# A change to a kernel

A Trainium2 kernel in Tile for eight cores. Each change is traced through the code before it is run; then its result is given, and at the end why.

## The inputs

From the reference program:

~~~python
D_MODEL = 2048
BATCH = 1
SEQ = 512
DEPTH = 1
D_CONV = D_MODEL // 2
CONV_WIDTH = 31
D_POOL = D_MODEL // 2
POOL_WINDOWS = (2, 4, 8, 16)
N_POOL_GROUPS = len(POOL_WINDOWS)
POOL_GROUP_DIM = D_POOL // N_POOL_GROUPS
N_BRANCHES = 2
D_IN_PROJ = 2 * D_CONV + D_POOL + N_BRANCHES * D_MODEL
D_FF = 5632
FFN_CONV_WIDTH = 3
PLE_DIM = 256
EPS = 1e-6
kernel_name = "hybrid_conformer_pool_gated_block"
_drawn_inputs = setup_float32
def setup_float32(seed: int = 0) -> dict:
    key = jax.random.key(0)
    ks = jax.random.split(key, 32)
    nrm = lambda k, shape, scale: jax.random.normal(k, shape, jnp.float32) * scale
    gain = lambda k, n: 1.0 + 0.01 * jax.random.normal(k, (n,), jnp.float32)
    return {
        "x": nrm(ks[0], (BATCH, SEQ, D_MODEL), 1.0),
        "p": nrm(ks[1], (DEPTH, BATCH, SEQ, PLE_DIM), 1.0),
        "mix_pre_g": gain(ks[2], D_MODEL),
        "w_in": nrm(ks[3], (D_MODEL, D_IN_PROJ), D_MODEL ** -0.5),
        "conv_a_w": nrm(ks[4], (CONV_WIDTH, D_CONV), CONV_WIDTH ** -0.5),
        "conv_a_b": nrm(ks[5], (D_CONV,), 0.01),
        "ln_a_g": gain(ks[6], D_CONV),
        "ln_a_b": nrm(ks[7], (D_CONV,), 0.01),
        "w_a_out": nrm(ks[8], (D_CONV, D_MODEL), D_CONV ** -0.5),
        "pool_w": nrm(ks[9], (N_POOL_GROUPS, POOL_GROUP_DIM, POOL_GROUP_DIM), POOL_GROUP_DIM ** -0.5),
        "pool_scale": 1.0 + 0.1 * jax.random.normal(ks[10], (D_POOL,), jnp.float32),
        "w_b_out": nrm(ks[11], (D_POOL, D_MODEL), D_POOL ** -0.5),
        "w_o": nrm(ks[12], (D_MODEL, D_MODEL), D_MODEL ** -0.5),
        "mix_post_g": gain(ks[13], D_MODEL),
        "ffn_pre_g": gain(ks[14], D_MODEL),
        "w_up": nrm(ks[15], (D_MODEL, 2 * D_FF), D_MODEL ** -0.5),
        "conv_f_w": nrm(ks[16], (FFN_CONV_WIDTH, 2 * D_FF), FFN_CONV_WIDTH ** -0.5),
        "conv_f_b": nrm(ks[17], (2 * D_FF,), 0.01),
        "w_down": nrm(ks[18], (D_FF, D_MODEL), D_FF ** -0.5),
        "ffn_post_g": gain(ks[19], D_MODEL),
        "w_ple": nrm(ks[20], (PLE_DIM, D_MODEL), PLE_DIM ** -0.5),
        "w_ple_gate": nrm(ks[21], (D_MODEL, D_MODEL), D_MODEL ** -0.5),
        "ple_post_g": gain(ks[22], D_MODEL),
    }
def setup_float32(seed=0):
    import zlib
    import numpy as np
    out = dict(_drawn_inputs(seed))
    spreads = {}
    factors = {'mix_pre_g': 6.708,
     'conv_a_b': 23.226,
     'ln_a_g': 46.657,
     'ln_a_b': 49.544,
     'mix_post_g': 30.668,
     'ffn_pre_g': 36.441,
     'conv_f_b': 37.076,
     'ffn_post_g': 173.955,
     'ple_post_g': 200.0}
    for name, (base, spread) in spreads.items():
        noise = np.random.default_rng([zlib.crc32(name.encode()), seed]).standard_normal(out[name].shape)
        drawn = base * np.exp(spread * noise) if base else spread * noise
        out[name] = __import__('jax').numpy.asarray(drawn.astype(out[name].dtype))
    for name, factor in factors.items():
        out[name] = (out[name] * factor).astype(out[name].dtype)
    return out
def setup_inputs():
    return {k: jnp.asarray(v).astype(jnp.bfloat16) for k, v in setup_float32(0).items()}
~~~

## The kernel

This version passes the check below.

~~~python
from concourse import bass, mybir
from concourse.masks import make_identity
G8 = [list(range(8))]
BF = mybir.dt.bfloat16
F32 = mybir.dt.float32
F16 = mybir.dt.float16
I32 = mybir.dt.int32
ALU = mybir.AluOpType
AF = mybir.ActivationFunctionType
AX = mybir.AxisListType
EPS = 1e-6
KB = 1024
ALL = ("core_a", "core_b", "hbm")
def input_shard_spec():
    return {
        "conv_a_w": (None, ALL),
        "conv_a_b": (ALL,),
        "ln_a_g": (ALL,),
        "ln_a_b": (ALL,),
        "w_a_out": (None, ALL),
        "w_b_out": (None, ALL),
        "w_o": (ALL, None),
        "w_down": (ALL, None),
    }
def kernel(tc, ins, outs):
    nc = tc.nc
    out = outs[0][0]
    x = ins["x"][0]
    pin = ins["p"][0, 0]
    ds = bass.ds
    pid = nc.sync.partition_id()
    pid_v = nc.vector.partition_id()
    from contextlib import ExitStack
    es = ExitStack()
    cst = es.enter_context(tc.sbuf_pool(name="cst", bufs=1))
    ar = es.enter_context(tc.sbuf_pool(name="arena", bufs=1))
    agp = es.enter_context(tc.sbuf_pool(name="agp", bufs=1))
    wk = es.enter_context(tc.sbuf_pool(name="wk", bufs=2))
    psm = es.enter_context(tc.psum_pool(name="psm", bufs=5))
    pst = es.enter_context(tc.psum_pool(name="pst", bufs=2))
    pss = es.enter_context(tc.psum_pool(name="pss", bufs=1))
    def at(name, shape, off, dt=BF, **kw):
        return ar.tile(shape, dt, name=name, offset=int(off * KB), **kw)
    xt = at("xt", [128, 4, 2048], 0)
    hT = at("hT", [128, 16, 512], 16, F16)
    win_ag = at("win_ag", [128, 16, 128], 32)
    win_av = at("win_av", [128, 16, 128], 36)
    win_b = at("win_b", [128, 16, 128], 40)
    win_ga = at("win_ga", [128, 16, 256], 44)
    win_gb = at("win_gb", [128, 16, 256], 52)
    diag = at("diag", [128, 31, 128], 60)
    poolw = at("poolw", [128, 8, 256], 68)
    wb = at("wb", [128, 8, 256], 72)
    pwT = at("pwT", [128, 8, 256], 76)
    wa = at("wa", [128, 8, 256], 124)
    Wp = at("Wp", [128, 8, 256], 128)
    wo = at("wo", [128, 2, 2048], 132)
    sgt = at("sgt", [128, 4, 512], 140, F16)
    for m in range(4):
        nc.sync.dma_start(out=xt[:, m, :], in_=x[m * 128:(m + 1) * 128, :])
    w_in = ins["w_in"]
    def win_load(t, base, wd):
        nc.sync.dma_start(out=t[:], in_=w_in[:, ds(pid * wd + base, wd)].rearrange("(j p) c -> p j c", p=128))
    prmA = cst.tile([16, 128], BF, name="prmA")
    prmB = cst.tile([102, 128], BF, name="prmB")
    nc.scalar.dma_start(out=prmA[:], in_=ins["mix_pre_g"].rearrange("(r c) -> r c", c=128))
    win_load(win_ag, 1024, 128)
    win_load(win_av, 0, 128)
    win_load(win_b, 2048, 128)
    nc.scalar.dma_start(out=prmB[0:16, :], in_=ins["ffn_pre_g"].rearrange("(r c) -> r c", c=128))
    nc.scalar.dma_start(out=prmB[16:47, :], in_=ins["conv_a_w"][:, :])
    nc.scalar.dma_start(out=prmB[47:48, :], in_=ins["ln_a_g"][:].unsqueeze(0))
    nc.scalar.dma_start(out=prmB[48:49, :], in_=ins["ln_a_b"][:].unsqueeze(0))
    nc.scalar.dma_start(out=prmB[49:57, :], in_=ins["pool_scale"].rearrange("(r c) -> r c", c=128))
    cab = cst.tile([128, 128], BF, name="cab")
    nc.scalar.dma_start(out=cab[:], in_=ins["conv_a_b"][:].partition_broadcast(128))
    win_load(win_ga, 3072, 256)
    win_load(win_gb, 5120, 256)
    cfw = ins["conv_f_w"]
    cfb = ins["conv_f_b"]
    for k in range(3):
        for s in range(2):
            nc.sync.dma_start(
                out=prmB[57 + k * 10 + s * 5:57 + k * 10 + s * 5 + 5, :],
                in_=cfw[k, ds(pid * 704 + s * 5632, 640)].rearrange("(r c) -> r c", c=128))
            nc.sync.dma_start(
                out=prmB[97 + k:98 + k, s * 64:(s + 1) * 64],
                in_=cfw[k, ds(pid * 704 + (s * 5632 + 640), 64)].unsqueeze(0))
    for s in range(2):
        nc.sync.dma_start(
            out=prmB[87 + s * 5:92 + s * 5, :],
            in_=cfb[ds(pid * 704 + s * 5632, 640)].rearrange("(r c) -> r c", c=128))
        nc.sync.dma_start(
            out=prmB[100:101, s * 64:(s + 1) * 64],
            in_=cfb[ds(pid * 704 + (s * 5632 + 640), 64)].unsqueeze(0))
    nc.sync.dma_start(out=poolw[:], in_=ins["pool_w"].rearrange("g (h p) d -> p (g h) d", p=128))
    nc.sync.dma_start(out=wb[:], in_=ins["w_b_out"].rearrange("(j p) c -> p j c", p=128))
    nc.sync.dma_start(out=wa[:], in_=ins["w_a_out"].rearrange("(j p) c -> p j c", p=128))
    nc.sync.dma_start(out=wo[:], in_=ins["w_o"].rearrange("(j p) c -> p j c", p=128))
    xo, pot, gb_ = [], [], []
    for h in range(2):
        t = cst.tile([128, 512], BF, name=f"xo{h}")
        for q in range(4):
            nc.sync.dma_start(out=t[q * 32:(q + 1) * 32, :], in_=x[ds(pid * 32 + h * 256, 32), q * 512:(q + 1) * 512])
        xo.append(t)
        t = cst.tile([32, 256], BF, name=f"po{h}")
        nc.sync.dma_start(out=t[:], in_=pin[ds(pid * 32 + h * 256, 32), :])
        pot.append(t)
    for nm in ("mix_post_g", "ffn_post_g", "ple_post_g"):
        t = cst.tile([128, 512], BF, name=nm)
        for q in range(4):
            nc.sync.dma_start(out=t[q * 32:(q + 1) * 32, :], in_=ins[nm][q * 512:(q + 1) * 512].partition_broadcast(32))
        gb_.append(t)
    identf = cst.tile([128, 128], F32, name="identf")
    make_identity(nc, identf[:])
    ident = cst.tile([128, 128], BF, name="ident")
    nc.vector.tensor_copy(ident[:], identf[:])
    ident16 = cst.tile([128, 128], F16, name="ident16")
    nc.vector.tensor_copy(ident16[:], identf[:])
    sel = cst.tile([128, 2, 32], BF, name="sel")
    nc.gpsimd.memset(sel[:], 0.0)
    base16 = cst.tile([128, 16], F32, name="base16")
    nc.vector.reduce_sum(base16[:], identf[:].rearrange("p (r a) -> p a r", a=16), axis=AX.X)
    for m in range(2):
        nc.vector.tensor_copy(sel[:, m, m * 16:(m + 1) * 16], base16[:])
    base32 = cst.tile([128, 32], F32, name="base32")
    nc.vector.reduce_sum(base32[:], identf[:].rearrange("p (q t) -> p t q", t=32), axis=AX.X)
    comb = cst.tile([128, 4, 32], F32, name="comb")
    nc.vector.tensor_copy(comb[:], base32[:].unsqueeze(1).to_broadcast([128, 4, 32]))
    onesf = cst.tile([128, 128], F32, name="onesf")
    nc.gpsimd.memset(onesf[:], 1.0)
    ctab = cst.tile([128, 8, 4], F32, name="ctab")
    etab = cst.tile([128, 8, 16], F32, name="etab")
    nc.gpsimd.memset(ctab[:], 0.0)
    nc.gpsimd.memset(etab[:], 1.0)
    for g in range(4):
        w = 2 ** (g + 1)
        nc.gpsimd.memset(ctab[:, 2 * g:2 * g + 2, g:g + 1], 1.0 / w)
        for t in range(w - 1):
            nc.gpsimd.memset(etab[:, 2 * g:2 * g + 2, t:t + 1], float(w) / (t + 1))
    cj = cst.tile([128, 4], F32, name="cj")
    ej = cst.tile([128, 16], F32, name="ej")
    nc.vector.tensor_copy(cj[:], ctab[:].rearrange("p a b -> p (a b)")[:, ds(pid_v * 4, 4)])
    nc.vector.tensor_copy(ej[:], etab[:].rearrange("p a b -> p (a b)")[:, ds(pid_v * 16, 16)])
    def rsqrt_of(src, n, scale, tag):
        ms = wk.tile([128, n], F32, name="ms" + tag)
        nc.vector.tensor_scalar(ms[:], src, scale, EPS, ALU.mult, ALU.add)
        hi = wk.tile([128, n], I32, name="hi" + tag)
        nc.vector.tensor_scalar(hi[:], ms[:].bitcast(I32), 1, None, ALU.logical_shift_right)
        yi = wk.tile([128, n], I32, name="yi" + tag)
        nc.vector.tensor_scalar(yi[:], hi[:], -1.0, 1597463007.0, ALU.mult, ALU.add)
        y = yi[:].bitcast(F32)
        for it in range(2):
            t = wk.tile([128, n], F32, name=f"nt{it}" + tag)
            if n == 1:
                nc.vector.scalar_tensor_tensor(t[:], y, ms[:], y, ALU.mult, ALU.mult)
            else:
                nc.vector.tensor_tensor(t[:], y, y, ALU.mult)
                nc.vector.tensor_tensor(t[:], t[:], ms[:], ALU.mult)
            nc.vector.tensor_scalar(t[:], t[:], -0.5, 1.5, ALU.mult, ALU.add)
            y2 = wk.tile([128, n], F32, name=f"ny{it}" + tag)
            nc.vector.tensor_tensor(y2[:], y, t[:], ALU.mult)
            y = y2[:]
        return y
    pA = pst.tile([128, 16], BF, name="tp")
    nc.tensor.transpose(pA[:], prmA[:], ident[0:16, 0:16])
    gT = cst.tile([128, 16], F32, name="gT")
    nc.vector.tensor_copy(gT[:], pA[:])
    junk = at("junk", [128, 2048], 80)
    ssx = cst.tile([128, 4], F32, name="ssx")
    for m in range(4):
        for e in range(2):
            tp = pst.tile([128, 8, 128], BF, name="tp")
            for i in range(8):
                j = e * 8 + i
                nc.tensor.transpose(tp[:, i, :], xt[:, m, j * 128:(j + 1) * 128], ident[:])
            nc.vector.tensor_tensor(
                hT[:, e * 8:(e + 1) * 8, m * 128:(m + 1) * 128], tp[:],
                gT[:, e * 8:(e + 1) * 8].unsqueeze(2).to_broadcast([128, 8, 128]), ALU.mult)
        nc.scalar.activation(junk[:], xt[:, m, :], AF.Square, accum_out=ssx[:, m:m + 1])
    rx = rsqrt_of(ssx[:], 4, 1.0 / 2048, "x")
    rdiag = at("rdiag", [128, 4, 128], 84, F32)
    for m in range(4):
        nc.vector.tensor_scalar(rdiag[:, m, :], identf[:], rx[:, m:m + 1], None, ALU.mult)
    pB = pst.tile([128, 101], BF, name="tp")
    nc.tensor.transpose(pB[:], prmB[0:101, :], ident[0:101, 0:101])
    prm = cst.tile([128, 101], F32, name="prm")
    nc.vector.tensor_copy(prm[:], pB[:])
    g2T = prm[:, 0:16]
    for k in range(31):
        nc.gpsimd.tensor_scalar(diag[:, k, :], identf[:], prm[:, 16 + k:17 + k], None, ALU.mult)
    def proj(wt, c0):
        ps = psm.tile([128, 512], F32, name="mm")
        for k in range(16):
            nc.tensor.matmul(ps[:], wt[:, k, c0:c0 + 128], hT[:, k, :], start=(k == 0), stop=(k == 15))
        return ps
    ps_g = proj(win_ag, 0)
    prb = pss.tile([128, 512], F32, name="st")
    for m in range(4):
        nc.tensor.matmul(prb[:, m * 128:(m + 1) * 128], onesf[:], rdiag[:, m, :], start=True, stop=True)
    rb = at("rb", [128, 512], 104, F32)
    nc.vector.tensor_copy(rb[:], prb[:])
    tg = wk.tile([128, 512], F32, name="f2k", bufs=3)
    nc.vector.tensor_tensor(tg[:], ps_g[:], rb[:], ALU.mult)
    sg = at("sg", [128, 512], 100, F16)
    nc.scalar.activation(sg[:], tg[:], AF.Sigmoid)
    ps_v = proj(win_av, 0)
    tv = at("tv", [128, 512], 102, F16)
    nc.vector.tensor_tensor(tv[:], ps_v[:], rb[:], ALU.mult)
    abuf = at("abuf", [128, 544], 106, F16)
    nc.gpsimd.memset(abuf[:, 0:30], 0.0)
    nc.vector.tensor_tensor(abuf[:, 30:542], tv[:], sg[:], ALU.mult)
    ps_b = proj(win_b, 0)
    pc = psm.tile([128, 4, 128], F32, name="mm")
    for m in range(4):
        for k in range(31):
            nc.tensor.matmul(pc[:, m, :], abuf[:, m * 128 + k:m * 128 + k + 128], diag[:, k, :], start=(k == 0), stop=(k == 30))
    ac = at("ac", [128, 4, 128], 108, F32)
    nc.vector.tensor_tensor(ac[:], pc[:], cab[:].unsqueeze(1).to_broadcast([128, 4, 128]), ALU.add)
    stl = cst.tile([128, 8], F32, name="stl")
    nc.vector.reduce_sum(stl[:, 0:4], ac[:], axis=AX.X)
    for m in range(4):
        junk2 = wk.tile([128, 512], BF, name="junk2", bufs=1)
        nc.scalar.activation(junk2[:, 0:128], ac[:, m, :], AF.Square, accum_out=stl[:, 4 + m:5 + m])
    sta = cst.tile([128, 8, 8], F32, name="sta")
    def allgather(dst, src):
        with tc.collective(replica_groups=G8, shared_outs=[dst], sems=1) as cc:
            (recv,) = cc.sems
            inc = cc.remote_dma_broadcast_einops(dst, src, remote_sem=recv, repeat="R p f -> S p R f")
            cc.wait_inc(recv, inc, acquire=[dst])
    allgather(sta[:], stl[:])
    ub = at("ub", [128, 528], 86, F32)
    nc.gpsimd.memset(ub[:, 0:16], 0.0)
    nc.vector.tensor_tensor(ub[:, 16:528], ps_b[:], rb[:], ALU.mult)
    M = at("M", [128, 512], 93.5, F32)
    sbuf2 = [at(f"s{i}", [128, 528], 88.5 + 2.5 * i, F32) for i in range(2)]
    for t in sbuf2:
        nc.gpsimd.memset(t[:, 0:16], 0.0)
    prev = ub
    for g in range(4):
        sh = 2 ** g
        s = sbuf2[g % 2]
        nc.vector.tensor_tensor(s[:, 16:528], prev[:, 16:528], prev[:, 16 - sh:528 - sh], ALU.add)
        if g == 0:
            nc.vector.tensor_scalar(M[:], s[:, 16:528], cj[:, 0:1], None, ALU.mult)
        else:
            nc.vector.scalar_tensor_tensor(M[:], s[:, 16:528], cj[:, g:g + 1], M[:], ALU.mult, ALU.add)
        prev = s
    nc.vector.tensor_tensor(M[:, 0:16], M[:, 0:16], ej[:], ALU.mult)
    pld = at("pld", [128, 512], 111, F16)
    nc.vector.tensor_tensor(pld[:], M[:], ub[:, 16:528], ALU.subtract)
    pall = agp.tile([128, 8, 512], F16, name="pall", offset=0)
    allgather(pall[:], pld[:])
    for i in range(4):
        ps = proj(win_ga if i < 2 else win_gb, (i % 2) * 128)
        tg = wk.tile([128, 512], F32, name="f2k", bufs=3)
        nc.vector.tensor_tensor(tg[:], ps[:], rb[:], ALU.mult)
        nc.scalar.activation(sgt[:, i, :], tg[:], AF.Sigmoid)
    for g in range(4):
        for dh in range(2):
            tp = pst.tile([128, 2, 128], BF, name="tp")
            for ch in range(2):
                nc.tensor.transpose(tp[:, ch, :], poolw[:, g * 2 + ch, dh * 128:(dh + 1) * 128], ident[:])
            i = g * 2 + dh
            nc.scalar.activation(pwT[:, i, :], tp[:].rearrange("p a b -> p (a b)"), AF.Copy, scale=prm[:, 49 + i:50 + i])
    for g in range(4):
        for ch in range(2):
            ps = psm.tile([128, 256], F32, name="mm")
            for dh in range(2):
                nc.tensor.matmul(ps[:], pwT[:, g * 2 + dh, ch * 128:(ch + 1) * 128], wb[:, g * 2 + dh, :], start=(dh == 0), stop=(dh == 1))
            nc.vector.tensor_copy(Wp[:, g * 2 + ch, :], ps[:])
    sm = cst.tile([128, 8], F32, name="sm")
    nc.vector.reduce_sum(sm[:], sta[:].rearrange("p r s -> p s r"), axis=AX.X)
    mu = cst.tile([128, 4], F32, name="mu")
    nc.vector.tensor_scalar(mu[:], sm[:, 0:4], 1.0 / 1024, None, ALU.mult)
    mu2 = cst.tile([128, 4], F32, name="mu2")
    nc.vector.tensor_tensor(mu2[:], mu[:], mu[:], ALU.mult)
    var = cst.tile([128, 4], F32, name="var")
    nc.vector.scalar_tensor_tensor(var[:], sm[:, 4:8], 1.0 / 1024, mu2[:], ALU.mult, ALU.subtract)
    nc.vector.tensor_scalar(var[:], var[:], 0.0, None, ALU.max)
    rl = rsqrt_of(var[:], 4, 1.0, "l")
    zt = at("zt", [128, 4, 128], 110, F16)
    tpz = pst.tile([128, 4, 128], F16, name="tp")
    for m in range(4):
        nc.vector.tensor_scalar(zt[:, m, :], ac[:, m, :], mu[:, m:m + 1], rl[:, m:m + 1], ALU.subtract, ALU.mult)
        nc.tensor.transpose(tpz[:, m, :], zt[:, m, :], ident16[:])
    lng, lnb = prm[:, 47:48], prm[:, 48:49]
    salu = at("salu", [128, 512], 112, F16)
    for h in range(2):
        zz = tpz[:, h * 2:(h + 1) * 2, :].rearrange("p a b -> p (a b)")
        sz = wk.tile([128, 256], F16, name="b1k", bufs=5)
        nc.scalar.activation(sz[:], zz, AF.Sigmoid, bias=lnb, scale=lng)
        hz = wk.tile([128, 256], F16, name="b1k", bufs=5)
        nc.vector.tensor_scalar(hz[:], zz, lng, lnb, ALU.mult, ALU.add)
        nc.vector.tensor_tensor(salu[:, h * 256:(h + 1) * 256], hz[:], sz[:], ALU.mult)
    sall = []
    for h in range(2):
        t = agp.tile([128, 8, 256], F16, name=f"sall{h}", offset=(8 + 4 * h) * KB)
        allgather(t[:], salu[:, h * 256:(h + 1) * 256])
        sall.append(t)
    w_up = ins["w_up"]
    wup = []
    for kq in range(4):
        t = ar.tile([128, 4, 1408], BF, name=f"wup{kq}", offset=kq * 11264)
        for s in range(2):
            nc.sync.dma_start(
                out=t[:, :, s * 704:(s + 1) * 704],
                in_=w_up[kq * 512:(kq + 1) * 512, ds(pid * 704 + s * 5632, 704)].rearrange("(j p) c -> p j c", p=128))
        wup.append(t)
    wpg = []
    for k in range(16):
        t = at(f"wpg{k}", [128, 2048], 80 + 4 * k)
        wpg.append(t)
    for k in range(11):
        nc.sync.dma_start(out=wpg[k][:], in_=ins["w_ple_gate"][k * 128:(k + 1) * 128, :])
    def alltoall(dst, src):
        with tc.collective(replica_groups=G8, shared_outs=[dst], sems=1) as cc:
            (recv,) = cc.sems
            inc = cc.remote_dma_broadcast_einops(dst, src, remote_sem=recv, rearrange="R (S a) m f -> S (R a) m f")
            cc.wait_inc(recv, inc, acquire=[dst])
    flip = [0]
    def evac(dst, src):
        flip[0] ^= 1
        if flip[0]:
            nc.vector.tensor_copy(dst, src)
        else:
            nc.scalar.copy(dst, src)
    rcv_o = []
    for h in range(2):
        hs = slice(h * 256, (h + 1) * 256)
        mT = wk.tile([128, 2, 256], F16, name="b1k", bufs=5)
        pyb = psm.tile([128, 2, 256], F32, name="mm")
        for nt in range(2):
            for r in range(8):
                nc.tensor.matmul(pyb[:, nt, :], Wp[:, r, nt * 128:(nt + 1) * 128], pall[:, r, hs], start=(r == 0), stop=(r == 7))
        t2 = wk.tile([128, 2, 256], F16, name="b1k", bufs=5)
        nc.vector.tensor_tensor(t2[:], pyb[:], sgt[:, 2:4, hs], ALU.mult)
        pya = psm.tile([128, 2, 256], F32, name="mm")
        for nt in range(2):
            for r in range(8):
                nc.tensor.matmul(pya[:, nt, :], wa[:, r, nt * 128:(nt + 1) * 128], sall[h][:, r, :], start=(r == 0), stop=(r == 7))
        t1 = wk.tile([128, 2, 256], F16, name="b1k", bufs=5)
        nc.vector.tensor_tensor(t1[:], pya[:], sgt[:, 0:2, hs], ALU.mult)
        for nt in range(2):
            nc.vector.tensor_tensor(
                mT[:, nt, :].rearrange("p (m s a) -> p s m a", m=2, s=8),
                t1[:, nt, :].rearrange("p (s m a) -> p s m a", m=2, s=8),
                t2[:, nt, :].rearrange("p (s m a) -> p s m a", m=2, s=8), ALU.add)
        big = at(f"bigo{h}", [128, 2, 2048], 44 + 8 * h, F16)
        for m in range(2):
            for ch in range(4):
                ps = psm.tile([128, 512], F32, name="mm")
                for k in range(2):
                    nc.tensor.matmul(ps[:], mT[:, k, m * 128:(m + 1) * 128], wo[:, k, ch * 512:(ch + 1) * 512], start=(k == 0), stop=(k == 1))
                evac(big[:, m, ch * 512:(ch + 1) * 512], ps[:])
        rc = at(f"rcvo{h}", [128, 2, 2048], 60 + 8 * h, F16)
        alltoall(rc[:], big[:])
        rcv_o.append(rc)
    for k in range(11, 16):
        nc.sync.dma_start(out=wpg[k][:], in_=ins["w_ple_gate"][k * 128:(k + 1) * 128, :])
    def reduce8(rc):
        po = psm.tile([128, 512], F32, name="mm")
        for m in range(2):
            for q in range(4):
                nc.tensor.matmul(po[q * 32:(q + 1) * 32, :], sel[:, m, :], rc[:, m, q * 512:(q + 1) * 512],
                                 start=(m == 0), stop=(m == 1), tile_position=(0, q * 32))
        return po
    def row_rstd(src, tag):
        ss = wk.tile([128, 1], F32, name="ss")
        jk = wk.tile([128, 512], BF, name="junk2", bufs=1)
        nc.scalar.activation(jk[:], src, AF.Square, accum_out=ss[:])
        pt = pss.tile([128, 1], F32, name="st")
        nc.tensor.matmul(pt[:], comb[:].rearrange("p q t -> p (q t)"), ss[:], start=True, stop=True)
        return rsqrt_of(pt[:], 1, 1.0 / 2048, "n")
    x1 = []
    h2a = []
    for h in range(2):
        po = reduce8(rcv_o[h])
        r = row_rstd(po[:], "o")
        t = wk.tile([128, 512], F32, name="f2k", bufs=3)
        nc.vector.scalar_tensor_tensor(t[:], po[:], r, gb_[0][:], ALU.mult, ALU.mult)
        xx = cst.tile([128, 512], F32, name=f"x1_{h}")
        nc.vector.tensor_tensor(xx[:], t[:], xo[h][:], ALU.add)
        x1.append(xx)
        r2 = row_rstd(xx[:], "h")
        hh = wk.tile([128, 512], F16, name="b1k", bufs=5)
        nc.vector.tensor_scalar(hh[:], xx[:], r2, None, ALU.mult)
        tp = pst.tile([128, 4, 4, 32], F16, name="tp")
        for b in range(4):
            nc.tensor.transpose(tp[:, b].rearrange("p q t -> p (q t)"), hh[:, b * 128:(b + 1) * 128], ident16[:])
        hm = wk.tile([128, 4, 4, 32], F16, name="b1k", bufs=5)
        nc.vector.tensor_tensor(hm[:], tp[:], g2T.rearrange("p (q b) -> p b q", b=4).unsqueeze(3).to_broadcast([128, 4, 4, 32]), ALU.mult)
        t = agp.tile([128, 8, 512], F16, name=f"h2a{h}", offset=8 * h * KB)
        allgather(t[:], hm[:].rearrange("p b q t -> p (b q t)"))
        h2a.append(t)
    wd = at("wd", [128, 6, 2048], 44)
    nc.sync.dma_start(out=wd[:, 0:3, :], in_=ins["w_down"][0:384, :].rearrange("(j p) c -> p j c", p=128))
    nc.sync.dma_start(out=wd[:, 3:5, :], in_=ins["w_down"][384:640, :].rearrange("(j p) c -> p j c", p=128))
    nc.sync.dma_start(out=wd[0:64, 5, :], in_=ins["w_down"][640:704, :])
    halo = cst.tile([128, 11, 2], F32, name="halo")
    acts = []
    for h in range(2):
        act = at(f"act{h}", [128, 6, 256], 68 + 4 * h)
        hv = h2a[h][:].rearrange("p r (b q t) -> p r b q t", b=4, q=4)
        for i, j in enumerate([0, 5, 1, 6, 2, 7, 3, 8, 4, 9, 10]):
            ps = psm.tile([128, 512], F32, name="mm")
            if h == 0:
                nc.vector.memset(ps[:, 0:2], 0.0)
            else:
                nc.vector.tensor_copy(ps[:, 0:2], halo[:, j, :])
            for k in range(16):
                wt = wup[k // 4][:, k % 4, :]
                rhs = hv[:, :, k % 4, k // 4, :]
                if j < 10:
                    c0 = j * 128 if j < 5 else 704 + (j - 5) * 128
                    nc.tensor.matmul(ps[:, 2:258], wt[:, c0:c0 + 128], rhs, start=(k == 0), stop=(k == 15))
                else:
                    for s in range(2):
                        c0 = 640 + 704 * s
                        nc.tensor.matmul(ps[64 * s:64 * s + 64, 2:258], wt[:, c0:c0 + 64], rhs, start=(k == 0), stop=(k == 15), tile_position=(0, 64 * s))
            if h == 0:
                nc.vector.tensor_copy(halo[:, j, :], ps[:, 256:258])
            if j < 10:
                cw = [prm[:, 57 + k * 10 + j:58 + k * 10 + j] for k in range(3)]
                cb = prm[:, 87 + j:88 + j]
            else:
                cw = [prm[:, 97 + k:98 + k] for k in range(3)]
                cb = prm[:, 100:101]
            c3 = wk.tile([128, 256], F32, name="c3", bufs=4)
            nc.scalar.activation(c3[:], ps[:, 2:258], AF.Identity, bias=cb, scale=cw[2])
            nc.vector.scalar_tensor_tensor(c3[:], ps[:, 1:257], cw[1], c3[:], ALU.mult, ALU.add)
            nc.vector.scalar_tensor_tensor(c3[:], ps[:, 0:256], cw[0], c3[:], ALU.mult, ALU.add)
            if j < 5:
                gl = wk.tile([128, 256], F32, name="gl")
                nc.scalar.activation(gl[:], c3[:], AF.Gelu_apprx_tanh)
            elif j < 10:
                nc.vector.tensor_tensor(
                    act[:, j - 5, :].rearrange("p (m s a) -> p s m a", m=2, s=8),
                    gl[:].rearrange("p (s m a) -> p s m a", m=2, s=8),
                    c3[:].rearrange("p (s m a) -> p s m a", m=2, s=8), ALU.mult)
            else:
                gl = wk.tile([128, 256], F32, name="gl")
                nc.scalar.activation(gl[0:64, :], c3[0:64, :], AF.Gelu_apprx_tanh)
                nc.vector.tensor_tensor(
                    act[0:64, 5, :].rearrange("p (m s a) -> p s m a", m=2, s=8),
                    gl[0:64, :].rearrange("p (s m a) -> p s m a", m=2, s=8),
                    c3[64:128, :].rearrange("p (s m a) -> p s m a", m=2, s=8), ALU.mult)
        acts.append(act)
    wple = at("wple", [128, 2, 2048], 32)
    nc.sync.dma_start(out=wple[:], in_=ins["w_ple"].rearrange("(j p) c -> p j c", p=128))
    rcv_f = []
    for h in range(2):
        big = at(f"bigf{h}", [128, 2, 2048], 8 * h)
        for m in range(2):
            for ch in range(4):
                ps = psm.tile([128, 512], F32, name="mm")
                for k in range(6):
                    kp = 128 if k < 5 else 64
                    nc.tensor.matmul(ps[:], acts[h][0:kp, k, m * 128:(m + 1) * 128], wd[0:kp, k, ch * 512:(ch + 1) * 512], start=(k == 0), stop=(k == 5))
                evac(big[:, m, ch * 512:(ch + 1) * 512], ps[:])
        rc = at(f"rcvf{h}", [128, 2, 2048], 16 + 8 * h)
        alltoall(rc[:], big[:])
        rcv_f.append(rc)
    for h in range(2):
        pf = reduce8(rcv_f[h])
        r = row_rstd(pf[:], "f")
        t = wk.tile([128, 512], F32, name="f2k", bufs=3)
        nc.vector.scalar_tensor_tensor(t[:], pf[:], r, gb_[1][:], ALU.mult, ALU.mult)
        x2b = wk.tile([128, 512], F16, name="b1k", bufs=5)
        nc.vector.tensor_tensor(x2b[:], t[:], x1[h][:], ALU.add)
        nc.vector.tensor_tensor(x1[h][:], t[:], x1[h][:], ALU.add)
        tp = pst.tile([128, 4, 128], F16, name="tp")
        for b in range(4):
            nc.tensor.transpose(tp[:, b, :], x2b[:, b * 128:(b + 1) * 128], ident16[:])
        x2T = wk.tile([128, 4, 4, 32], F16, name="b1k", bufs=5)
        nc.vector.tensor_copy(x2T[:].rearrange("p b q t -> p b (q t)"), tp[:])
        tpp = pst.tile([128, 2, 32], BF, name="tp")
        for k in range(2):
            nc.tensor.transpose(tpp[:, k, :], pot[h][:, k * 128:(k + 1) * 128], ident[0:32, 0:32])
        pT = wk.tile([128, 2, 32], BF, name="pT")
        nc.vector.tensor_copy(pT[:], tpp[:])
        pp = psm.tile([128, 512], F32, name="mm")
        for k in range(2):
            for q in range(4):
                nc.tensor.matmul(pp[q * 32:(q + 1) * 32, :], pT[:, k, :], wple[:, k, q * 512:(q + 1) * 512], start=(k == 0), stop=(k == 1), tile_position=(0, q * 32))
        pe = psm.tile([128, 512], F32, name="mm")
        for k in range(16):
            for q in range(4):
                nc.tensor.matmul(pe[q * 32:(q + 1) * 32, :], x2T[:, k % 4, k // 4, :], wpg[k][:, q * 512:(q + 1) * 512], start=(k == 0), stop=(k == 15), tile_position=(0, q * 32))
        sp = wk.tile([128, 512], F32, name="f2k", bufs=3)
        nc.scalar.activation(sp[:], pe[:], AF.Sigmoid)
        e = wk.tile([128, 512], F32, name="f2k", bufs=3)
        nc.vector.tensor_tensor(e[:], pp[:], sp[:], ALU.mult)
        r = row_rstd(e[:], "e")
        t = wk.tile([128, 512], F32, name="f2k", bufs=3)
        nc.vector.scalar_tensor_tensor(t[:], e[:], r, gb_[2][:], ALU.mult, ALU.mult)
        fo = wk.tile([128, 512], BF, name="b1k", bufs=5)
        nc.vector.tensor_tensor(fo[:], t[:], x1[h][:], ALU.add)
        ev = agp.tile([128, 8, 512], BF, name=f"ev{h}", offset=8 * h * KB)
        allgather(ev[:], fo[:])
        for q in range(4):
            eng = nc.sync if q % 2 else nc.scalar
            eng.dma_start(
                out=out[h * 256:(h + 1) * 256, q * 512:(q + 1) * 512].rearrange("(r t) f -> t r f", t=32),
                in_=ev[q * 32:(q + 1) * 32, :, :])
    es.close()
~~~

## The check

Each version is built for the chip and then run in the instruction-level simulator with its race detector on. The run must end, and the outputs must be finite and agree with the reference within bounds. A version can fail by a data race, a semaphore race, a deadlock, NaN or inf, wrong values, a read of memory that it has not written, or a refusal by the build. The simulator fills memory that was never written with NaN and refuses most reads of bytes that still belong to an earlier tile. Tile gives a tile its slot at its first write; tiles of one tag take their slots in the order in which the code first writes them, while other ready work may be reordered; a deadlock over slots is found when the kernel is built.

## Change 1, to the kernel above

~~~diff
--- before.py
+++ after.py
@@ -42,29 +42,34 @@
     def at(name, shape, off, dt=BF, **kw):
         return ar.tile(shape, dt, name=name, offset=int(off * KB), **kw)
     xt = at("xt", [128, 4, 2048], 0)
-    hT = at("hT", [128, 16, 512], 16, F16)
-    win_ag = at("win_ag", [128, 16, 128], 32)
-    win_av = at("win_av", [128, 16, 128], 36)
-    win_b = at("win_b", [128, 16, 128], 40)
-    win_ga = at("win_ga", [128, 16, 256], 44)
-    win_gb = at("win_gb", [128, 16, 256], 52)
-    diag = at("diag", [128, 31, 128], 60)
-    poolw = at("poolw", [128, 8, 256], 68)
-    wb = at("wb", [128, 8, 256], 72)
-    pwT = at("pwT", [128, 8, 256], 76)
-    wa = at("wa", [128, 8, 256], 124)
-    Wp = at("Wp", [128, 8, 256], 128)
-    wo = at("wo", [128, 2, 2048], 132)
-    sgt = at("sgt", [128, 4, 512], 140, F16)
-    for m in range(4):
-        nc.sync.dma_start(out=xt[:, m, :], in_=x[m * 128:(m + 1) * 128, :])
+    hT = at("hT", [128, 16, 512], 50, F16)
+    win_ag = at("win_ag", [128, 16, 128], 16)
+    win_av = at("win_av", [128, 16, 128], 20)
+    win_b = at("win_b", [128, 16, 128], 24)
+    win_ga = at("win_ga", [128, 16, 256], 66)
+    win_gb = at("win_gb", [128, 16, 256], 74)
+    diag = at("diag", [128, 31, 128], 82)
+    poolw = at("poolw", [128, 8, 256], 90)
+    wb = at("wb", [128, 8, 256], 94)
+    pwT = at("pwT", [128, 8, 256], 98)
+    wa = at("wa", [128, 8, 256], 126)
+    Wp = at("Wp", [128, 8, 256], 130)
+    wo = at("wo", [128, 2, 2048], 134)
+    sgt = at("sgt", [128, 2, 4, 256], 142, F16)
     w_in = ins["w_in"]
     def win_load(t, base, wd):
         nc.sync.dma_start(out=t[:], in_=w_in[:, ds(pid * wd + base, wd)].rearrange("(j p) c -> p j c", p=128))
     prmA = cst.tile([16, 128], BF, name="prmA")
-    prmB = cst.tile([102, 128], BF, name="prmB")
+    prmB = cst.tile([57, 128], BF, name="prmB")
+    prmC = cst.tile([44, 128], BF, name="prmC")
+    def x_load(m):
+        nc.sync.dma_start(out=xt[:, m, :], in_=x[m * 128:(m + 1) * 128, :])
     nc.scalar.dma_start(out=prmA[:], in_=ins["mix_pre_g"].rearrange("(r c) -> r c", c=128))
+    x_load(0)
+    x_load(1)
     win_load(win_ag, 1024, 128)
+    x_load(2)
+    x_load(3)
     win_load(win_av, 0, 128)
     win_load(win_b, 2048, 128)
     nc.scalar.dma_start(out=prmB[0:16, :], in_=ins["ffn_pre_g"].rearrange("(r c) -> r c", c=128))
@@ -76,27 +81,27 @@
     nc.scalar.dma_start(out=cab[:], in_=ins["conv_a_b"][:].partition_broadcast(128))
     win_load(win_ga, 3072, 256)
     win_load(win_gb, 5120, 256)
+    nc.sync.dma_start(out=poolw[:], in_=ins["pool_w"].rearrange("g (h p) d -> p (g h) d", p=128))
+    nc.sync.dma_start(out=wb[:], in_=ins["w_b_out"].rearrange("(j p) c -> p j c", p=128))
+    nc.sync.dma_start(out=wa[:], in_=ins["w_a_out"].rearrange("(j p) c -> p j c", p=128))
+    nc.sync.dma_start(out=wo[:], in_=ins["w_o"].rearrange("(j p) c -> p j c", p=128))
     cfw = ins["conv_f_w"]
     cfb = ins["conv_f_b"]
     for k in range(3):
         for s in range(2):
             nc.sync.dma_start(
-                out=prmB[57 + k * 10 + s * 5:57 + k * 10 + s * 5 + 5, :],
+                out=prmC[k * 10 + s * 5:k * 10 + s * 5 + 5, :],
                 in_=cfw[k, ds(pid * 704 + s * 5632, 640)].rearrange("(r c) -> r c", c=128))
             nc.sync.dma_start(
-                out=prmB[97 + k:98 + k, s * 64:(s + 1) * 64],
+                out=prmC[40 + k:41 + k, s * 64:(s + 1) * 64],
                 in_=cfw[k, ds(pid * 704 + (s * 5632 + 640), 64)].unsqueeze(0))
     for s in range(2):
         nc.sync.dma_start(
-            out=prmB[87 + s * 5:92 + s * 5, :],
+            out=prmC[30 + s * 5:35 + s * 5, :],
             in_=cfb[ds(pid * 704 + s * 5632, 640)].rearrange("(r c) -> r c", c=128))
         nc.sync.dma_start(
-            out=prmB[100:101, s * 64:(s + 1) * 64],
+            out=prmC[43:44, s * 64:(s + 1) * 64],
             in_=cfb[ds(pid * 704 + (s * 5632 + 640), 64)].unsqueeze(0))
-    nc.sync.dma_start(out=poolw[:], in_=ins["pool_w"].rearrange("g (h p) d -> p (g h) d", p=128))
-    nc.sync.dma_start(out=wb[:], in_=ins["w_b_out"].rearrange("(j p) c -> p j c", p=128))
-    nc.sync.dma_start(out=wa[:], in_=ins["w_a_out"].rearrange("(j p) c -> p j c", p=128))
-    nc.sync.dma_start(out=wo[:], in_=ins["w_o"].rearrange("(j p) c -> p j c", p=128))
     xo, pot, gb_ = [], [], []
     for h in range(2):
         t = cst.tile([128, 512], BF, name=f"xo{h}")
@@ -111,6 +116,16 @@
         for q in range(4):
             nc.sync.dma_start(out=t[q * 32:(q + 1) * 32, :], in_=ins[nm][q * 512:(q + 1) * 512].partition_broadcast(32))
         gb_.append(t)
+    w_up = ins["w_up"]
+    wup = [ar.tile([128, 4, 1408], BF, name=f"wup{kq}", offset=o * KB) for kq, o in enumerate((0, 16, 28, 39))]
+    def wup_load(kq):
+        r = []
+        for s in range(2):
+            r.append(nc.sync.dma_start(
+                out=wup[kq][:, :, s * 704:(s + 1) * 704],
+                in_=w_up[kq * 512:(kq + 1) * 512, ds(pid * 704 + s * 5632, 704)].rearrange("(j p) c -> p j c", p=128)))
+        return r
+    wup_load(2)
     identf = cst.tile([128, 128], F32, name="identf")
     make_identity(nc, identf[:])
     ident = cst.tile([128, 128], BF, name="ident")
@@ -166,7 +181,7 @@
     nc.tensor.transpose(pA[:], prmA[:], ident[0:16, 0:16])
     gT = cst.tile([128, 16], F32, name="gT")
     nc.vector.tensor_copy(gT[:], pA[:])
-    junk = at("junk", [128, 2048], 80)
+    junk = at("junk", [128, 2048], 102)
     ssx = cst.tile([128, 4], F32, name="ssx")
     for m in range(4):
         for e in range(2):
@@ -174,40 +189,47 @@
             for i in range(8):
                 j = e * 8 + i
                 nc.tensor.transpose(tp[:, i, :], xt[:, m, j * 128:(j + 1) * 128], ident[:])
+            hs = slice(m * 128, (m + 1) * 128)
+            nv = 8 if e == 0 else 4
             nc.vector.tensor_tensor(
-                hT[:, e * 8:(e + 1) * 8, m * 128:(m + 1) * 128], tp[:],
-                gT[:, e * 8:(e + 1) * 8].unsqueeze(2).to_broadcast([128, 8, 128]), ALU.mult)
+                hT[:, e * 8:e * 8 + nv, hs], tp[:, 0:nv, :],
+                gT[:, e * 8:e * 8 + nv].unsqueeze(2).to_broadcast([128, nv, 128]), ALU.mult)
+            for i in range(nv, 8):
+                nc.scalar.activation(hT[:, e * 8 + i, hs], tp[:, i, :], AF.Copy, scale=gT[:, e * 8 + i:e * 8 + i + 1])
         nc.scalar.activation(junk[:], xt[:, m, :], AF.Square, accum_out=ssx[:, m:m + 1])
     rx = rsqrt_of(ssx[:], 4, 1.0 / 2048, "x")
-    rdiag = at("rdiag", [128, 4, 128], 84, F32)
+    rdiag = at("rdiag", [128, 4, 128], 123, F32)
     for m in range(4):
         nc.vector.tensor_scalar(rdiag[:, m, :], identf[:], rx[:, m:m + 1], None, ALU.mult)
-    pB = pst.tile([128, 101], BF, name="tp")
-    nc.tensor.transpose(pB[:], prmB[0:101, :], ident[0:101, 0:101])
-    prm = cst.tile([128, 101], F32, name="prm")
+    pB = pst.tile([128, 57], BF, name="tp")
+    nc.tensor.transpose(pB[:], prmB[:], ident[0:57, 0:57])
+    prm = cst.tile([128, 57], F32, name="prm")
     nc.vector.tensor_copy(prm[:], pB[:])
     g2T = prm[:, 0:16]
     for k in range(31):
-        nc.gpsimd.tensor_scalar(diag[:, k, :], identf[:], prm[:, 16 + k:17 + k], None, ALU.mult)
+        nc.vector.tensor_scalar(diag[:, k, :], ident[:], prm[:, 16 + k:17 + k], None, ALU.mult)
     def proj(wt, c0):
         ps = psm.tile([128, 512], F32, name="mm")
         for k in range(16):
             nc.tensor.matmul(ps[:], wt[:, k, c0:c0 + 128], hT[:, k, :], start=(k == 0), stop=(k == 15))
         return ps
-    ps_g = proj(win_ag, 0)
+    ps_g = psm.tile([128, 512], F32, name="mm")
+    for h in range(2):
+        for k in range(16):
+            nc.tensor.matmul(ps_g[:, h * 256:(h + 1) * 256], win_ag[:, k, :], hT[:, k, h * 256:(h + 1) * 256], start=(k == 0), stop=(k == 15))
     prb = pss.tile([128, 512], F32, name="st")
     for m in range(4):
         nc.tensor.matmul(prb[:, m * 128:(m + 1) * 128], onesf[:], rdiag[:, m, :], start=True, stop=True)
-    rb = at("rb", [128, 512], 104, F32)
+    rb = at("rb", [128, 512], 114, F32)
     nc.vector.tensor_copy(rb[:], prb[:])
     tg = wk.tile([128, 512], F32, name="f2k", bufs=3)
     nc.vector.tensor_tensor(tg[:], ps_g[:], rb[:], ALU.mult)
-    sg = at("sg", [128, 512], 100, F16)
+    sg = at("sg", [128, 512], 112, F16)
     nc.scalar.activation(sg[:], tg[:], AF.Sigmoid)
     ps_v = proj(win_av, 0)
-    tv = at("tv", [128, 512], 102, F16)
+    tv = at("tv", [128, 512], 113, F16)
     nc.vector.tensor_tensor(tv[:], ps_v[:], rb[:], ALU.mult)
-    abuf = at("abuf", [128, 544], 106, F16)
+    abuf = at("abuf", [128, 544], 116, F16)
     nc.gpsimd.memset(abuf[:, 0:30], 0.0)
     nc.vector.tensor_tensor(abuf[:, 30:542], tv[:], sg[:], ALU.mult)
     ps_b = proj(win_b, 0)
@@ -215,7 +237,7 @@
     for m in range(4):
         for k in range(31):
             nc.tensor.matmul(pc[:, m, :], abuf[:, m * 128 + k:m * 128 + k + 128], diag[:, k, :], start=(k == 0), stop=(k == 30))
-    ac = at("ac", [128, 4, 128], 108, F32)
+    ac = at("ac", [128, 4, 128], 118, F32)
     nc.vector.tensor_tensor(ac[:], pc[:], cab[:].unsqueeze(1).to_broadcast([128, 4, 128]), ALU.add)
     stl = cst.tile([128, 8], F32, name="stl")
     nc.vector.reduce_sum(stl[:, 0:4], ac[:], axis=AX.X)
@@ -223,17 +245,21 @@
         junk2 = wk.tile([128, 512], BF, name="junk2", bufs=1)
         nc.scalar.activation(junk2[:, 0:128], ac[:, m, :], AF.Square, accum_out=stl[:, 4 + m:5 + m])
     sta = cst.tile([128, 8, 8], F32, name="sta")
-    def allgather(dst, src):
+    sends = {}
+    def after(d, prev):
+        tc.add_manual_dep(d.ins, prev.ins.name, mybir.DependencyInfo(mybir.DependencyClass.Sync, mybir.DependencyReason.DATA), reason="dma turn")
+    def allgather(dst, src, key):
         with tc.collective(replica_groups=G8, shared_outs=[dst], sems=1) as cc:
             (recv,) = cc.sems
             inc = cc.remote_dma_broadcast_einops(dst, src, remote_sem=recv, repeat="R p f -> S p R f")
+            sends[key] = cc.last_trigger
             cc.wait_inc(recv, inc, acquire=[dst])
-    allgather(sta[:], stl[:])
-    ub = at("ub", [128, 528], 86, F32)
+    allgather(sta[:], stl[:], "stats")
+    ub = at("ub", [128, 528], 102, F32)
     nc.gpsimd.memset(ub[:, 0:16], 0.0)
     nc.vector.tensor_tensor(ub[:, 16:528], ps_b[:], rb[:], ALU.mult)
-    M = at("M", [128, 512], 93.5, F32)
-    sbuf2 = [at(f"s{i}", [128, 528], 88.5 + 2.5 * i, F32) for i in range(2)]
+    M = at("M", [128, 512], 109.5, F32)
+    sbuf2 = [at(f"s{i}", [128, 528], 104.5 + 2.5 * i, F32) for i in range(2)]
     for t in sbuf2:
         nc.gpsimd.memset(t[:, 0:16], 0.0)
     prev = ub
@@ -247,15 +273,21 @@
             nc.vector.scalar_tensor_tensor(M[:], s[:, 16:528], cj[:, g:g + 1], M[:], ALU.mult, ALU.add)
         prev = s
     nc.vector.tensor_tensor(M[:, 0:16], M[:, 0:16], ej[:], ALU.mult)
-    pld = at("pld", [128, 512], 111, F16)
+    pld = at("pld", [128, 512], 121, F16)
     nc.vector.tensor_tensor(pld[:], M[:], ub[:, 16:528], ALU.subtract)
     pall = agp.tile([128, 8, 512], F16, name="pall", offset=0)
-    allgather(pall[:], pld[:])
-    for i in range(4):
-        ps = proj(win_ga if i < 2 else win_gb, (i % 2) * 128)
-        tg = wk.tile([128, 512], F32, name="f2k", bufs=3)
-        nc.vector.tensor_tensor(tg[:], ps[:], rb[:], ALU.mult)
-        nc.scalar.activation(sgt[:, i, :], tg[:], AF.Sigmoid)
+    allgather(pall[:], pld[:], "pld")
+    def gates(h):
+        hs = slice(h * 256, (h + 1) * 256)
+        for i in range(2):
+            ps = psm.tile([128, 2, 256], F32, name="mm")
+            for nt in range(2):
+                for k in range(16):
+                    nc.tensor.matmul(ps[:, nt, :], (win_ga, win_gb)[i][:, k, nt * 128:(nt + 1) * 128], hT[:, k, hs], start=(k == 0), stop=(k == 15))
+            tg = wk.tile([128, 2, 256], F32, name="f2k", bufs=3)
+            nc.vector.tensor_tensor(tg[:], ps[:], rb[:, hs].unsqueeze(1).to_broadcast([128, 2, 256]), ALU.mult)
+            nc.scalar.activation(sgt[:, h, 2 * i:2 * i + 2, :], tg[:], AF.Sigmoid)
+    gates(0)
     for g in range(4):
         for dh in range(2):
             tp = pst.tile([128, 2, 128], BF, name="tp")
@@ -279,13 +311,13 @@
     nc.vector.scalar_tensor_tensor(var[:], sm[:, 4:8], 1.0 / 1024, mu2[:], ALU.mult, ALU.subtract)
     nc.vector.tensor_scalar(var[:], var[:], 0.0, None, ALU.max)
     rl = rsqrt_of(var[:], 4, 1.0, "l")
-    zt = at("zt", [128, 4, 128], 110, F16)
+    zt = at("zt", [128, 4, 128], 120, F16)
     tpz = pst.tile([128, 4, 128], F16, name="tp")
     for m in range(4):
         nc.vector.tensor_scalar(zt[:, m, :], ac[:, m, :], mu[:, m:m + 1], rl[:, m:m + 1], ALU.subtract, ALU.mult)
         nc.tensor.transpose(tpz[:, m, :], zt[:, m, :], ident16[:])
     lng, lnb = prm[:, 47:48], prm[:, 48:49]
-    salu = at("salu", [128, 512], 112, F16)
+    salu = at("salu", [128, 512], 122, F16)
     for h in range(2):
         zz = tpz[:, h * 2:(h + 1) * 2, :].rearrange("p a b -> p (a b)")
         sz = wk.tile([128, 256], F16, name="b1k", bufs=5)
@@ -296,23 +328,16 @@
     sall = []
     for h in range(2):
         t = agp.tile([128, 8, 256], F16, name=f"sall{h}", offset=(8 + 4 * h) * KB)
-        allgather(t[:], salu[:, h * 256:(h + 1) * 256])
+        allgather(t[:], salu[:, h * 256:(h + 1) * 256], f"silu{h}")
         sall.append(t)
-    w_up = ins["w_up"]
-    wup = []
-    for kq in range(4):
-        t = ar.tile([128, 4, 1408], BF, name=f"wup{kq}", offset=kq * 11264)
-        for s in range(2):
-            nc.sync.dma_start(
-                out=t[:, :, s * 704:(s + 1) * 704],
-                in_=w_up[kq * 512:(kq + 1) * 512, ds(pid * 704 + s * 5632, 704)].rearrange("(j p) c -> p j c", p=128))
-        wup.append(t)
-    wpg = []
-    for k in range(16):
-        t = at(f"wpg{k}", [128, 2048], 80 + 4 * k)
-        wpg.append(t)
-    for k in range(11):
-        nc.sync.dma_start(out=wpg[k][:], in_=ins["w_ple_gate"][k * 128:(k + 1) * 128, :])
+    for d in wup_load(3):
+        after(d, sends["pld"])
+    for kq in (0, 1):
+        for d in wup_load(kq):
+            after(d, sends["silu1"])
+    wpg = [at(f"wpg{k}", [128, 2048], o) for k, o in enumerate([106 + 4 * i for i in range(10)] + [58 + 4 * i for i in range(6)])]
+    def wpg_load(k):
+        return nc.sync.dma_start(out=wpg[k][:], in_=ins["w_ple_gate"][k * 128:(k + 1) * 128, :])
     def alltoall(dst, src):
         with tc.collective(replica_groups=G8, shared_outs=[dst], sems=1) as cc:
             (recv,) = cc.sems
@@ -328,36 +353,36 @@
     rcv_o = []
     for h in range(2):
         hs = slice(h * 256, (h + 1) * 256)
+        if h == 1:
+            gates(1)
         mT = wk.tile([128, 2, 256], F16, name="b1k", bufs=5)
         pyb = psm.tile([128, 2, 256], F32, name="mm")
         for nt in range(2):
             for r in range(8):
                 nc.tensor.matmul(pyb[:, nt, :], Wp[:, r, nt * 128:(nt + 1) * 128], pall[:, r, hs], start=(r == 0), stop=(r == 7))
         t2 = wk.tile([128, 2, 256], F16, name="b1k", bufs=5)
-        nc.vector.tensor_tensor(t2[:], pyb[:], sgt[:, 2:4, hs], ALU.mult)
+        nc.vector.tensor_tensor(t2[:], pyb[:], sgt[:, h, 2:4, :], ALU.mult)
         pya = psm.tile([128, 2, 256], F32, name="mm")
         for nt in range(2):
             for r in range(8):
                 nc.tensor.matmul(pya[:, nt, :], wa[:, r, nt * 128:(nt + 1) * 128], sall[h][:, r, :], start=(r == 0), stop=(r == 7))
         t1 = wk.tile([128, 2, 256], F16, name="b1k", bufs=5)
-        nc.vector.tensor_tensor(t1[:], pya[:], sgt[:, 0:2, hs], ALU.mult)
+        nc.vector.tensor_tensor(t1[:], pya[:], sgt[:, h, 0:2, :], ALU.mult)
         for nt in range(2):
             nc.vector.tensor_tensor(
                 mT[:, nt, :].rearrange("p (m s a) -> p s m a", m=2, s=8),
                 t1[:, nt, :].rearrange("p (s m a) -> p s m a", m=2, s=8),
                 t2[:, nt, :].rearrange("p (s m a) -> p s m a", m=2, s=8), ALU.add)
-        big = at(f"bigo{h}", [128, 2, 2048], 44 + 8 * h, F16)
+        big = at(f"bigo{h}", [128, 2, 2048], 82 - 16 * h, F16)
         for m in range(2):
             for ch in range(4):
                 ps = psm.tile([128, 512], F32, name="mm")
                 for k in range(2):
                     nc.tensor.matmul(ps[:], mT[:, k, m * 128:(m + 1) * 128], wo[:, k, ch * 512:(ch + 1) * 512], start=(k == 0), stop=(k == 1))
                 evac(big[:, m, ch * 512:(ch + 1) * 512], ps[:])
-        rc = at(f"rcvo{h}", [128, 2, 2048], 60 + 8 * h, F16)
+        rc = at(f"rcvo{h}", [128, 2, 2048], 90 - 16 * h, F16)
         alltoall(rc[:], big[:])
         rcv_o.append(rc)
-    for k in range(11, 16):
-        nc.sync.dma_start(out=wpg[k][:], in_=ins["w_ple_gate"][k * 128:(k + 1) * 128, :])
     def reduce8(rc):
         po = psm.tile([128, 512], F32, name="mm")
         for m in range(2):
@@ -391,16 +416,24 @@
         hm = wk.tile([128, 4, 4, 32], F16, name="b1k", bufs=5)
         nc.vector.tensor_tensor(hm[:], tp[:], g2T.rearrange("p (q b) -> p b q", b=4).unsqueeze(3).to_broadcast([128, 4, 4, 32]), ALU.mult)
         t = agp.tile([128, 8, 512], F16, name=f"h2a{h}", offset=8 * h * KB)
-        allgather(t[:], hm[:].rearrange("p b q t -> p (b q t)"))
+        allgather(t[:], hm[:].rearrange("p b q t -> p (b q t)"), f"h2{h}")
         h2a.append(t)
-    wd = at("wd", [128, 6, 2048], 44)
-    nc.sync.dma_start(out=wd[:, 0:3, :], in_=ins["w_down"][0:384, :].rearrange("(j p) c -> p j c", p=128))
-    nc.sync.dma_start(out=wd[:, 3:5, :], in_=ins["w_down"][384:640, :].rearrange("(j p) c -> p j c", p=128))
-    nc.sync.dma_start(out=wd[0:64, 5, :], in_=ins["w_down"][640:704, :])
+    wd = at("wd", [128, 6, 2048], 82)
+    wdl = [
+        nc.sync.dma_start(out=wd[:, 0:3, :], in_=ins["w_down"][0:384, :].rearrange("(j p) c -> p j c", p=128)),
+        nc.sync.dma_start(out=wd[:, 3:5, :], in_=ins["w_down"][384:640, :].rearrange("(j p) c -> p j c", p=128)),
+        nc.sync.dma_start(out=wd[0:64, 5, :], in_=ins["w_down"][640:704, :]),
+    ]
+    for d in wdl + [wpg_load(k) for k in range(16)]:
+        after(d, sends["h21"])
+    pC = pst.tile([128, 44], BF, name="tp")
+    nc.tensor.transpose(pC[:], prmC[:], ident[0:44, 0:44])
+    prc = cst.tile([128, 44], F32, name="prc")
+    nc.vector.tensor_copy(prc[:], pC[:])
     halo = cst.tile([128, 11, 2], F32, name="halo")
     acts = []
     for h in range(2):
-        act = at(f"act{h}", [128, 6, 256], 68 + 4 * h)
+        act = at(f"act{h}", [128, 6, 256], 11 if h == 0 else 146)
         hv = h2a[h][:].rearrange("p r (b q t) -> p r b q t", b=4, q=4)
         for i, j in enumerate([0, 5, 1, 6, 2, 7, 3, 8, 4, 9, 10]):
             ps = psm.tile([128, 512], F32, name="mm")
@@ -421,11 +454,11 @@
             if h == 0:
                 nc.vector.tensor_copy(halo[:, j, :], ps[:, 256:258])
             if j < 10:
-                cw = [prm[:, 57 + k * 10 + j:58 + k * 10 + j] for k in range(3)]
-                cb = prm[:, 87 + j:88 + j]
+                cw = [prc[:, k * 10 + j:k * 10 + j + 1] for k in range(3)]
+                cb = prc[:, 30 + j:31 + j]
             else:
-                cw = [prm[:, 97 + k:98 + k] for k in range(3)]
-                cb = prm[:, 100:101]
+                cw = [prc[:, 40 + k:41 + k] for k in range(3)]
+                cb = prc[:, 43:44]
             c3 = wk.tile([128, 256], F32, name="c3", bufs=4)
             nc.scalar.activation(c3[:], ps[:, 2:258], AF.Identity, bias=cb, scale=cw[2])
             nc.vector.scalar_tensor_tensor(c3[:], ps[:, 1:257], cw[1], c3[:], ALU.mult, ALU.add)
@@ -446,11 +479,11 @@
                     gl[0:64, :].rearrange("p (s m a) -> p s m a", m=2, s=8),
                     c3[64:128, :].rearrange("p (s m a) -> p s m a", m=2, s=8), ALU.mult)
         acts.append(act)
-    wple = at("wple", [128, 2, 2048], 32)
+    wple = at("wple", [128, 2, 2048], 50)
     nc.sync.dma_start(out=wple[:], in_=ins["w_ple"].rearrange("(j p) c -> p j c", p=128))
     rcv_f = []
     for h in range(2):
-        big = at(f"bigf{h}", [128, 2, 2048], 8 * h)
+        big = at(f"bigf{h}", [128, 2, 2048], 28 * h)
         for m in range(2):
             for ch in range(4):
                 ps = psm.tile([128, 512], F32, name="mm")
@@ -458,7 +491,7 @@
                     kp = 128 if k < 5 else 64
                     nc.tensor.matmul(ps[:], acts[h][0:kp, k, m * 128:(m + 1) * 128], wd[0:kp, k, ch * 512:(ch + 1) * 512], start=(k == 0), stop=(k == 5))
                 evac(big[:, m, ch * 512:(ch + 1) * 512], ps[:])
-        rc = at(f"rcvf{h}", [128, 2, 2048], 16 + 8 * h)
+        rc = at(f"rcvf{h}", [128, 2, 2048], 16 + 20 * h)
         alltoall(rc[:], big[:])
         rcv_f.append(rc)
     for h in range(2):
@@ -497,7 +530,7 @@
         fo = wk.tile([128, 512], BF, name="b1k", bufs=5)
         nc.vector.tensor_tensor(fo[:], t[:], x1[h][:], ALU.add)
         ev = agp.tile([128, 8, 512], BF, name=f"ev{h}", offset=8 * h * KB)
-        allgather(ev[:], fo[:])
+        allgather(ev[:], fo[:], f"out{h}")
         for q in range(4):
             eng = nc.sync if q % 2 else nc.scalar
             eng.dma_start(
~~~

### Trace

**Step 1. The hunks.**
- Arena: new offsets for `hT`, the five `win_*` tiles, `diag`, `poolw`, `wb`, `pwT`, `wa`, `Wp`, `wo`; `sgt` becomes `[128,2,4,256]`. `prmB` is split into 57 rows plus `prmC` with 44. The x loads interleave with `win_load`.
- Loads: pool and output weights move ahead of the conv_f rows, which now land in `prmC`.
- `wup` is created early at 0, 16, 28 and 39 KiB; `wup_load(2)` is issued early.
- `hT` evacuation is split between Vector and Scalar for e=1. `prm` has 57 columns. `diag` moves to Vector. `ps_g` is formed in two column halves.
- `allgather` takes a key and records `cc.last_trigger`; `after` adds a Sync dependency.
- Gates become `gates(0)` and `gates(1)`. `wup` 3, 0, 1, then `wd` and all `wpg`, wait on triggers.
- `bigo*`, `rcvo*`, `wd`, `act*`, `wple`, `bigf1`, `rcvf1` move. `pC`/`prc` is new.

**Step 2. Arena map, early phase (KiB).** xt 0–16, win_ag 16–20, win_av 20–24, win_b 24–28, wup2 28–39, wup3 39–50 (4·1408·2 = 11264 bytes = 11 KiB), hT 50–66, win_ga 66–74, win_gb 74–82, diag 82–89.75, poolw 90–94, wb 94–98, pwT 98–102. Above these: junk 102–106, ub 102–104.06, s0 104.5–106.56, s1 107–109.06, M 109.5–111.5, sg 112–113, tv 113–114, rb 114–116, abuf 116–117.06, ac 118–120, zt 120–121, pld 121–122, salu 122–123, rdiag 123–125, wa 126–130, Wp 130–134, wo 134–142, sgt 142–146. Only junk overlaps others, namely ub and s0. Its last writer, the Square for m=3, precedes both in the code, so their first writes can wait for it. No live pair overlaps.

**Step 3. Is any later owner placed over a tile still needed?**
- wup0 0–11 follows xt, whose last readers are the transposes and Squares. wup1 16–27 follows win_ag, win_av and win_b, last read by `proj(win_b, 0)`.
- bigo0 at 82 follows diag (conv done). rcvo0 at 90–98 follows poolw and wb, both read in the Wp section.
- bigo1 is at 82−16 = 66–74 over win_ga, rcvo1 at 74–82 over win_gb. `gates(1)` reads both, but it stands at the head of the h=1 body, before bigo1's first write and the second alltoall.
- wd 82–106 covers diag, bigo0, poolw, wb, rcvo0, pwT, ub and part of s0; all are read earlier in code order.
- wpg0–9 cover 106–146: rb and sgt are last read in the h=1 mixing body, wo in its matmuls. wpg10–15 cover 58–82: hT, win_ga, win_gb, bigo1, rcvo1, with rcvo1 last read by `reduce8(rcv_o[1])`.
- act0 11–14 lies between wup0's end and 16, over dead xt only. act1 146–149 is fresh.
- wple 50–58 lies over hT, which `gates(1)` read last.
- bigf0 0–8 over wup0; rcvf0 16–24 over wup1; bigf1 28–36 over wup2; rcvf1 36–44 over wup2 and wup3. All four wup tiles end with the h=1 FFN pass, before `bigf0`. act0 at 11–14 stays outside bigf0 while it is still read.

Every owner's last reader precedes the successor's first writer in the code, so no slot cycle appears.

**Step 4. Space.** The arena top goes from 144 to 149 KiB; agp is 16 KiB. cst sums to about 15,300 bytes with prmC and prc. wk is about 20,100 bytes: f2k 6144, b1k 5120, c3 4096, gl 2048, junk2 1024, and the small tiles. The total is near 200 KiB, while the Trainium skill's SBUF page gives about 208 usable on trn2. It fits with some 8 KiB left. PSUM remains 5+2+1 = 8 banks.

**Step 5. prmB and prmC rows.** prmB rows 0–15, 16–46, 47, 48, 49–56 are all written, 57 in total. The highest read column of prm is `49+i` with i=7, column 56. prmC: k=0,s=0 gives 0–4; k=1,s=1 gives 15–19; k=2,s=1 gives 25–29; biases 30–39; tails 40–42 in two 64-column halves; row 43 in two halves. All 44 rows are written. Reads `k*10+j`, `30+j`, `40+k` and `43` are the old indices less 57. `prc` is written before the FFN loop, so no unwritten column is read.

**Step 6. hT split.** For e=0, nv=8 and Vector writes 0–7. For e=1, nv=4: Vector writes hT 8–11 and Scalar writes 12–15 with `gT[:, 12:13]` through `15:16`. All 16 columns are covered for each m. Both engines read one `tp` bank: could they collide? The PSUM page says even two reads in one bank and quadrant collide. Both accesses are to the same tile, however, and Tile serialises two engines on one bank within a tensor. Scalar reading bf16 from PSUM and taking a [128,1] scale is legal. The per-element product is unchanged.

**Step 7. diag and ps_g.** `ident` holds exact 0 and 1, so `diag` equals its old rounded values; its scalar is an fp32 column of prm. In ps_g, h=0 runs k=0..15 on columns 0–255, then h=1 starts on 256–511. The second `start` clears bits over the whole bank, but only after the first group's k=15, since TensorE runs matmuls in queue order and nothing accumulates into the first half afterwards. Could the scheduler move an h=1 matmul forward while h=0 waits for Scalar's columns? Tile tracks the bank for this tile, and same-engine pairs keep queue order, which closes it.

**Step 8. Gates.** `gates(0)` writes `sgt[:, 0, 0:2, :]` from win_ga and `2:4` from win_gb; `gates(1)` does the same at index 1. Consumers read `sgt[:, h, 2:4, :]` for the pool path and `0:2` for conv, matching the old i<2 split. PSUM `[128,2,256]` fp32 is exactly one bank with sequential groups. `rb[:, hs]` broadcasts to the tile's shape. `hs` inside `gates` is local, so the outer `hs` survives. f2k keeps three buffers, each freed by its Sigmoid.

**Step 9. Manual dependencies.** `after(wup3, pld)`, `after(wup0/1, silu1)`, `after(wd and wpg, h21)`: every trigger precedes its DMA in the code. Can a trigger wait on something behind it on the sync queue? The pld path needs w_in, x and parameter loads; the h21 path needs wa, wo, xo and gains, all issued earlier. FFN needs wup0, wup1 and wup3, which wait only on pld and silu1. By its bytes, the later wple waits for hT alone. There is no cycle on a core. Across cores, peers' readiness for h2a1 needs sall released, a matter of compute already fed. How `cc.last_trigger` and class `Sync` behave is not printed; these edges only delay loads, and overlapping bytes are guarded by tile releases instead.

**Step 10. Remaining places.** All `allgather` calls carry a key: stats, pld, silu0/1, h20/h21, out0/1. `wpg_load` runs for k=0..15, and its tiles are read only at the end. The 64 unwritten partitions of `wd[:, 5]` are avoided by `kp = 64`. pC takes a pst slot in code order and is drained at once by the copy to prc. The prmB transpose has 57 outputs; the odd tail zeroes one unused half-word of its own bank.

**Step 11. Weighing.** No fault came out of the trace. The riskiest access is rcvo1, written by peers at 74–82 KiB where win_gb sits; it is closed by `gates(1)` preceding the second `alltoall` together with tile release. What remains uncertain is the unseen trigger handle behind the new Sync edges. The forecast is a pass.

Verdict before the run: it passes the check (chance of passing: 77 in 100).

### Result

The version passed the check.

## Why change 1 passed

A near version deadlocked:

~~~text
concourse.bass_interp.DeadlockException: Deadlock detected!
Tile bigo0_939 (needed by I-943, InstTensorCopy from kernel.py::350) is waiting for a slot of tag 'offset=51200 bytes=8192 bufs=1 align_bytes=32' of pool 'arena' (bufs=1); live tiles on the bytes of that tag's free slots: hT_120.
Tile mm_960 (needed by I-961, InstMatmult from kernel.py::381) is waiting for a slot of tag 'mm' (without tag= or offset=, a tile's tag is its name) of pool 'psm' (bufs=5); all of that tag's slots are held by mm_940, mm_944, mm_948, mm_952, mm_956.
[cut]
~~~

From that version to this one:

~~~diff
--- before.py
+++ after.py
@@ -374,5 +374,5 @@
                 t1[:, nt, :].rearrange("p (s m a) -> p s m a", m=2, s=8),
                 t2[:, nt, :].rearrange("p (s m a) -> p s m a", m=2, s=8), ALU.add)
-        big = at(f"bigo{h}", [128, 2, 2048], 50 + 8 * h, F16)
+        big = at(f"bigo{h}", [128, 2, 2048], 82 - 16 * h, F16)
         for m in range(2):
             for ch in range(4):
@@ -381,5 +381,5 @@
                     nc.tensor.matmul(ps[:], mT[:, k, m * 128:(m + 1) * 128], wo[:, k, ch * 512:(ch + 1) * 512], start=(k == 0), stop=(k == 1))
                 evac(big[:, m, ch * 512:(ch + 1) * 512], ps[:])
-        rc = at(f"rcvo{h}", [128, 2, 2048], 66 + 8 * h, F16)
+        rc = at(f"rcvo{h}", [128, 2, 2048], 90 - 16 * h, F16)
         alltoall(rc[:], big[:])
         rcv_o.append(rc)
~~~

The place most easily broken is the output staging of the first half. `gates(1)` now stands inside the h=1 body, so `hT` (50–66 KiB), `win_ga` (66–74) and `win_gb` (74–82) stay live past the first write of every h=0 `mm` tile.

The line `big = at(f"bigo{h}", [128, 2, 2048], 82 - 16 * h, F16)` puts `bigo0` on 82–90, over `diag`, which the convolution has finished with. `rcvo0` at 90–98 covers `poolw` and `wb`, last read for `pwT` and `Wp`. Of the four staging tiles only `bigo1` and `rcvo1` take 66–82, and their writes follow `gates(1)`.

The near version had `50 + 8 * h`: its message names offset 51200, which is 50·1024, and the live tile `hT_120`. The copy I-943 into `bigo0` waited for `hT`. The wo matmul I-961 found all five `mm` slots held, by `mm_940` to `mm_956`: their numbers run in steps of four from just after `bigo0_939`, which fits two matmuls and one copy each, so they are the first five wo results, whose evacuation also needed `bigo0`. The `mm` tiles of `gates(1)`, whose matmuls would end `hT`, come later in that tag. That closes the cycle. Its `rcvo0` at 66 would also have lain over live `win_ga`; this is not named in the part of the message shown.

The deciding rule comes from the message: a tile gets its bytes only when the live tile there is released.

On a chip. No chip run of this version is shown, and a pass in the simulator leaves that open.

The trace in hindsight. The forecast was right. Step 3 decided it: it put `bigo0` over `diag`, `rcvo0` over `poolw` and `wb`, and `bigo1`/`rcvo1` after `gates(1)`. Step 11 ranked `rcvo1` riskiest; the near run broke at `bigo0`, whose placement step 3 had closed.

Step 9 is false in "which wait only on pld and silu1": `wup0` at 0–11 also waits for `xt`, and `wup1` at 16–27 for `win_ag`, `win_av` and `win_b`, as step 3 itself says. The recounted space figures hold: about 15,300 and 20,100 bytes, near 200 KiB in all.

Step 9 left `cc.last_trigger` and the `Sync` class as unprinted; the pass settles that these edges build and run without a cycle in this version.

To carry over. When a reader such as `gates(1)` is moved later in a kernel with fixed arena offsets, check every tile first written before it for overlap with the bytes it still reads, and check whether its own results queue in a PSUM tag behind those writers.
